# A change to a kernel

A Trainium2 kernel in raw Bass. Each change is traced through the code before it is run; then its result is given, and at the end why.

## The inputs

From the reference program:

~~~python
D_MODEL = 1024
BATCH = 1
SEQ = 256
DEPTH = 4
N_MIXERS = 3
N_A = (DEPTH + 2) // 3
N_B = (DEPTH + 1) // 3
N_C = DEPTH // 3
EPS = 1e-6
GM_CHUNK = 128
GM_GROUPS = 8
GM_INNER = 2 * D_MODEL
GM_GROUP_DIM = GM_INNER // GM_GROUPS
MLA_HEADS = 8
MLA_Q_RANK = D_MODEL // 4
MLA_KV_RANK = D_MODEL // 8
MLA_NOPE = 128
MLA_ROPE = 64
MLA_V = 128
ROPE_THETA = 10000.0
ATTN_BLOCK = 128
HG_HEADS = 8
HG_DK = 128
HG_DV = D_MODEL // HG_HEADS
HG_CHUNK = 64
FF_DIM = 2816
CONV_W = 3
DEPTH_2 = 2
D_MIX = D_MODEL
GROUP_DIM = 64
W_A = D_MIX // 4
W_SSD = D_MIX // 2
W_CONF = D_MIX - W_A - W_SSD
A_CONV = 3
SSD_HEAD_DIM = 64
SSD_HEADS = W_SSD // SSD_HEAD_DIM
SSD_GROUPS = 2
SSD_STATE = 128
SSD_CONV = 4
SSD_CHUNK = 128
SSD_XBC = W_SSD + 2 * SSD_GROUPS * SSD_STATE
CONF_KERNEL = 31
IN_COLS = 3 * W_A + W_SSD + SSD_XBC + SSD_HEADS + 2 * W_CONF
D_FF = ((8 * D_MODEL // 3 + 127) // 128) * 128
N_EXPERTS = 8
TOP_K = 2
D_FF_EXPERT = 7 * D_MODEL // 2
MOE_BLOCK = 128
EPS_2 = 1e-5
def setup_inputs(seed=0):
    out = dict(first_inputs(seed))
    for name, value in second_inputs(seed + 1).items():
        if name != "x":
            out[name + "_2"] = value
    return out
def setup_inputs(seed=0):
    import zlib
    import numpy as np
    out = dict(_drawn_inputs(seed))
    spreads = {}
    factors = {'conf_ln_g_2': 3.507,
     'conf_ln_b_2': 4.223,
     'norm_final_2': 8.125,
     'mla_q_norm_g': 3.006,
     'ssd_norm_w_2': 3.172,
     'norm_ffn_2': 2.934}
    for name, (base, spread) in spreads.items():
        noise = np.random.default_rng([zlib.crc32(name.encode()), seed]).standard_normal(out[name].shape)
        drawn = base * np.exp(spread * noise) if base else spread * noise
        out[name] = __import__('jax').numpy.asarray(drawn.astype(out[name].dtype))
    for name, factor in factors.items():
        out[name] = (out[name] * factor).astype(out[name].dtype)
    return out
~~~

## The kernel

This version passes the check below. Parts that the changes do not touch are left out, as marked.

~~~python
from contextlib import ExitStack
import concourse.bass as bass
from concourse import mybir
import numpy as np
F32 = mybir.dt.float32
I32 = mybir.dt.int32
ALU = mybir.AluOpType
ACT = mybir.ActivationFunctionType
AX_X = mybir.AxisListType.X
P = 128
TOK = 256
D = 1024
KD = D // P
DEPTH, DEPTH_2 = 4, 2
# ... lines 15 to 17 left out
GM_INNER, GM_GROUPS = 2048, 8
# ... lines 19 to 26 left out
EXPERTS, EF = 8, 3584
KE = EF // P
UNIT = 32
RANK_UNITS = [4, 3, 3, 3, 3, 3, 2]
RANKS = len(RANK_UNITS)
LOOP_UNITS = 2
MORE = [(0, 128), (0, 192), (1, 96), (1, 160), (1, 224), (2, 96), (2, 160), (3, 96), (4, 96), (6, 64)]
ENTRIES = EXPERTS + len(MORE)
UP_CHUNKS = [(4, 512), (4, 512), (4, 512), (2, 256)]
UP_SLOTS, DOWN_SLOTS = 14, 7
SLOTS = UP_SLOTS + DOWN_SLOTS
SLOT = 4096
LEVELS = [128, 64, 32, 16, 8, 4, 2, 1]
NEG = -1e30
RING = 4
SLAB_TILES = 16
ADA_TILES = 6 * D // P
# ... lines 44 to 49 stand in the diff
    "hg_in": (16, 16), "hg_o": (4, 16), "ff_up": (KF, 16), "ff_down": (16, KF // 2),
    "hy_in": (11, 16), "hy_out": (4, 16), "sw_up": (KF, 16), "sw_down": (16, KF // 2),
# ... lines 52 to 54 left out
    for kind, i in stages:
# ... lines 56 to 73 left out
def column_layout():
# ... lines 75 to 83 left out
    ]:
        at[name] = n
# ... lines 86 to 95 stand in the diff
        self.seen = {}
        self.made = 0
    def tick(self):
        self.made += 1
        return self.sem
    def own(self, eng):
        eng.wait_ge(self.sem, self.made)
    def wait(self, eng, n=1):
        self.seen[eng] = self.seen.get(eng, 0) + n
        eng.wait_ge(self.sem, self.seen[eng])
    def now(self, eng):
        return self.seen.get(eng, 0)
    def skip(self, eng, n):
        self.seen[eng] = self.seen.get(eng, 0) + n
def build(nc, ins, out, stages=STAGES):
# ... lines 111 to 115 left out
    with ExitStack() as ctx:
        def sb(name, shape, dt=F32):
            return ctx.enter_context(nc.sbuf_tensor(name, shape, dt))
        def sem(name):
            return ctx.enter_context(nc.semaphore(name))
        ring = sb("ring", [P, RING, SLAB_TILES * P])
        X = sb("X", [P, KD, TOK])
        H = sb("H", [P, KD, TOK])
        T = sb("T", [P, KD, TOK])
        C = sb("C", [P, 4, 2, TOK])
        A = sb("A", [P, 32, TOK])
        B = sb("B", [P, 64, TOK])
        R = sb("R", [P, TOK])
        S = sb("S", [P, 2, TOK])
        dg = sb("dg", [P, 2, P])
        U = sb("U", [P, KD, TOK + 4])
        dtw = sb("dtw", [P, KD * UNIT])
        posi = sb("posi", [P, TOK], I32)
        rt = sb("rt", [P, 6, 2, EXPERTS])
        vec = sb("vec", [P, NCOL])
        con = sb("con", [P, NCONST])
        mod = sb("mod", [P, DEPTH * 48])
        cact = sb("cact", [P, D])
        acol = sb("acol", [P, KD])
        gcol = sb("gcol", [P, KD])
        eps = sb("eps", [P, 2])
        wsbs = sb("wsbs", [P, 2 * GM_GROUPS * P])
        small = sb("small", [P, 64])
# ... lines 144 to 146 left out
        ps = [ctx.enter_context(nc.psum_tensor(f"ps{i}", [P, 512], F32)) for i in range(8)]
        ident = con[:, CONST["ident"]:CONST["ident"] + P]
        tri = con[:, CONST["tri"]:CONST["tri"] + P]
        negm = con[:, CONST["neg"]:CONST["neg"] + P]
        ones = con[:, CONST["ones"]:CONST["ones"] + P]
        fold = con[:, CONST["fold"]:CONST["fold"] + P]
        mean = con[:, CONST["mean"]:CONST["mean"] + P]
        ones_wide = con[:, CONST["ones"]:CONST["ones"] + TOK]
        def V(name, i=0, n=1):
            return vec[:, COL[name] + i:COL[name] + i + n]
        def sel(h):
            return con[:, CONST["sel"] + h * P:CONST["sel"] + (h + 1) * P]
# ... lines 159 to 169 stand in the diff
        slab_done = sem("slab_done")
        pe_done = Count(sem("pe_done"))
# ... lines 172 to 175 left out
        act_done = Count(sem("act_done"))
        act_pe = Count(sem("act_pe"))
        dve_act = Count(sem("dve_act"))
        dve_pe = Count(sem("dve_pe"))
        h_ready = Count(sem("h_ready"))
        sq_ready = Count(sem("sq_ready"))
        stat_done = Count(sem("stat_done"))
# ... lines 183 to 190 left out
        root_done = Count(sem("root_done"))
        diag_made = Count(sem("diag_made"))
        spread_done = Count(sem("spread_done"))
# ... lines 194 to 205 left out
        side_copied = sem("side_copied")
        side_added = sem("side_added")
# ... lines 208 to 213 stand in the diff
        hg_squared = Count(sem("hg_squared"))
        hg_gated = Count(sem("hg_gated"))
# ... lines 216 to 218 left out
        def norm_of(kind, i):
            fresh = kind == "final_2" or (kind, i) == ("gmlp", 0)
            if kind == "final_2":
                return fresh, None, COL["norm_final_2"], None, None
            if kind in ("hybrid", "swiglu", "moe"):
                return fresh, None, COL["norm_mix_2" if kind == "hybrid" else "norm_ffn_2"] + i * KD, None, None
            m = i * 48 + (24 if kind == "ffn" else 0)
            return fresh, m, COL["ffn_g" if kind == "ffn" else "mix_g"] + i * KD, m + KD, m + 2 * KD
# ... lines 227 to 263 left out
        flat_c = C[:, :, :, :].rearrange("p a b t -> p (a b t)")
# ... lines 265 to 292 left out
        before, total = {}, dict(freed)
# ... lines 294 to 301 left out
        before["moe"] = total
# ... lines 303 to 315 stand in the diff
                src = ins["w_" + name]
                s = 0
                if name == "hy_in":
                    sp.wait_ge(slab_done, g0 - RING)
                    sp.dma_start(dtw[:, :], ins["w_dt"][use]).then_inc(dt_ready, 16)
# ... lines 321 to 331 stand in the diff
                        for b in range(RING):
                            g = g0 + s + b
                            sp.wait_ge(slab_done, i * RING + (g - RING + 1))
# ... lines 335 to 340 stand in the diff
                    sp.dma_start(ring[:, g % RING, 0:tiles * P], src[use * n + t])\
                      .then_inc(w_ready[g % RING], 16)
            def expert(r, e):
                for n in range(SLOTS):
# ... lines 345 to 348 left out
                    if not isinstance(need, int) or need > 0:
                        sp.wait_ge(moe_used, need)
                    src = ins["w_moe_up"][e * UP_SLOTS + n] if n < UP_SLOTS else \
                        ins["w_moe_down"][e * DOWN_SLOTS + (n - UP_SLOTS)]
                    sp.dma_start(slot_of[b], src).then_inc(moe_ready[b], 16)
            sp.wait_ge(slab_done, slabs_before_moe)
            sp.wait_ge(plan_ready, 1)
            for r in range(RANKS):
                expert(r, sp.value_load(plan_i[0:1, r:r + 1], min_val=0, max_val=EXPERTS - 1))
            sp.wait_ge(plan_ready, 2)
            end = sp.value_load(plan_i[0:1, ENTRIES:ENTRIES + 1], min_val=EXPERTS, max_val=ENTRIES)
            with sp.Fori(RANKS, end) as r:
                expert(r, sp.value_load(plan_i[0:1, bass.ds(r, 1)], min_val=0, max_val=EXPERTS - 1))
            h_ready.wait(sp, h_total - KD)
            for m in range(4):
                h_ready.wait(sp, 2)
                sp.dma_start(out[:, 2 * m:2 * m + 2, :], H[:, 2 * m:2 * m + 2, :]).then_inc(out_done, 16)
# ... lines 366 to 372 stand in the diff
                buf, ready, _ = ada_place(q)
# ... lines 374 to 379 stand in the diff
                        pool.wait_ge(ada_used, ADA_FIRST + q - ADA_DEEP + 1)
                    buf, ready, _ = ada_place(q)
                    pool.dma_start(buf, ins["w_ada"][ADA_FIRST + q]).then_inc(ready, 16)
# ... lines 383 to 391 stand in the diff
            def bank_wait(sec, m, r=0):
                _, who = bank_uses(sec[0])
                pe.wait_ge({"act": free_act, "dve": free_dve}[who], r + (before[sec][who] + m - 3))
            def pair(bank, slot, src, n=TOK):
# ... lines 396 to 400 left out
            def pair_as_made(bank, slot):
                for j in range(2):
                    for k in range(KD):
                        if j == 0:
                            h_ready.wait(pe)
                        last = mm(bank[:, j * TOK:(j + 1) * TOK], ring[:, slot, k * 256 + j * P:k * 256 + j * P + P],
                                  H[:, k, :], start=(k == 0), stop=(k == KD - 1))
                return last
            def first_product(sec, shifted, sums):
                g0 = first_slab[sec]
                n = TOK + 1 if shifted else TOK
                slab_wait(g0)
# ... lines 413 to 470 left out
            def gemm_out(sec, src, tile_wait=None):
                g0 = first_slab[sec]
                for m in range(4):
# ... lines 474 to 478 left out
                    for j in range(2):
                        bank = ps[7][:, 0:TOK] if m == 3 and j else ps[m][:, j * TOK:(j + 1) * TOK]
                        for k in range(KD):
                            if tile_wait is not None and m == 0 and j == 0:
# ... lines 483 to 492 left out
            def token_sums(col, tiles, wait=lambda n: None, bank=6):
                for n, tile in enumerate(tiles):
                    wait(n)
                    for t in range(2):
                        last = mm(ps[bank][:, col + t:col + t + 1], tile[:, t * P:(t + 1) * P], mean[:, 0:1],
                                  start=n + t == 0, stop=n == len(tiles) - 1 and t == 1)
                return last
            def last_sums(m):
                for k in (2 * m, 2 * m + 1):
                    for t in range(2):
                        last = mm(ps[5][:, t:t + 1], U[:, k, t * P:(t + 1) * P], mean[:, 0:1],
                                  start=k + t == 0, stop=k == KD - 1 and t == 1)
                return last
            def spread_roots():
                diag_made.wait(pe)
                for t in range(2):
                    last = mm(ps[6][:, (2 + t) * P:(3 + t) * P], ones, dg[:, t, :], start=True, stop=True)
                last.then_inc(spread_done.sem, 1)
            def summed(bank=6):
                token_sums(0, [S[:, 0, :], T[:, 7, :]], lambda n: sq_ready.wait(pe), bank).then_inc(stat_done.sem, 1)
            def norm(kind, i):
                _, shift, _, _, _ = norm_of(kind, i)
                if kind == "moe":
                    return
# ... lines 517 to 528 stand in the diff
            def two_norms():
                def sums():
                    token_sums(0, [S[:, 0, :], T[:, 7, :]], lambda n: sq_ready.wait(pe))
                    sq_ready.wait(pe)
                    token_sums(2, [S[:, 1, :], T[:, 6, :]]).then_inc(stat_done.sem, 1)
                first_product(("hy_in", 0), False, sums)
            def gmlp(i):
# ... lines 536 to 545 stand in the diff
                        for k in range(KD):
# ... lines 547 to 553 stand in the diff
                for half in range(2):
                    last = mm(ps[4 + half][:, :], ones, wsbs[:, half * 512:half * 512 + 512], start=True, stop=True)
                last.then_inc(pe_done.sem, 1)
                for m in range(GM_GROUPS + 1, 2 * GM_GROUPS):
                    slab_wait(g0 + m)
                    bank_wait(sec, m)
                    pair(ps[m % 4], (g0 + m) % RING, H).then_inc(slab_done, 1)
# ... lines 561 to 576 left out
                gemm_deep(("gm_out", j), A, KG, 1, product_wait)
            def ffn(i):
# ... lines 579 to 584 left out
            def mla(i):
# ... lines 586 to 588 left out
                token_sums(2, [B[:, 2, :]]).then_inc(pe_done.sem, 1)
# ... lines 590 to 834 left out
            def moe(_):
# ... lines 836 to 884 left out
                def scatter(r, loop=False):
                    for m in range(4):
# ... lines 887 to 895 left out
                        last.then_inc(side_done, 1)
# ... lines 897 to 902 stand in the diff
                    for c, (slots, width) in enumerate(UP_CHUNKS):
# ... lines 904 to 957 left out
                for r in range(RANKS):
                    if r:
                        pe.wait_ge(side_copied, r * 3 + 1)
# ... lines 961 to 967 stand in the diff
            pe.wait_ge(con_ready, 16)
            run({"norm": norm, "two_norms": two_norms, "ada": lambda _: None, "gmlp": gmlp, "ffn": ffn, "mla": mla, "hgrn": hgrn,
                 "hybrid": hybrid, "swiglu": swiglu, "moe": moe})
# ... lines 971 to 976 stand in the diff
            first = S[:, :, :].rearrange("p a t -> p (a t)")
            def evac(sec, func, dst):
# ... lines 979 to 998 left out
            def root(dst, src, n, e=0):
                return af(dst, src, ACT.Sqrt, bias=eps[:, e:e + 1], scale=1.0 / n)
            def tiles(buf, m0=0):
# ... lines 1002 to 1011 stand in the diff
                            .then_inc(h_ready.sem, 1)
            def two_norms():
                stat_done.skip(act, 1)
                dve_act.wait(act)
                af(small[:, 24:26], small[:, 24:26], ACT.Sqrt)
                af(small[:, 28:30], small[:, 26:28], ACT.Sqrt, bias=eps[:, 1:2]).then_inc(root_done.tick(), 1)
# ... lines 1018 to 1023 stand in the diff
                if i == 0:
# ... lines 1025 to 1035 left out
                def gelu_u(m):
                    act.wait_ge(slab_done, g0 + GM_GROUPS + m + 1)
# ... lines 1038 to 1040 left out
                dve_act.wait(act)
                root(small[:, 20:22], small[:, 18:20], GM_INNER).then_inc(act_done.tick(), 1)
                dve_act.wait(act)
# ... lines 1044 to 1049 left out
            def ffn(i):
# ... lines 1051 to 1053 left out
                def one(m, b, i4):
# ... lines 1055 to 1059 left out
                    src = first if isinstance(m, int) and m == 0 else ps[b % 4]
                    for half in range(2):
                        c = m * 8 + (COL["ff_conv"] + i * KF * 8 + half * 4)
                        ins = af(C[:, b % 4, half, :], src[:, half * TOK:(half + 1) * TOK], ACT.Identity,
                                 bias=vec[:, bass.ds(c + 3, 1)], scale=vec[:, bass.ds(c + 2, 1)])
# ... lines 1065 to 1212 left out
            def hybrid(i):
                sec, g0 = ("hy_in", i), first_slab[("hy_in", i)]
                d0 = before[sec]["dve"]
                def last_taps(t, k0):
                    act.wait_ge(slab_done, g0 + t + 1)
                    for j in range(2):
                        w = COL["conv_ssd"] + (i * 8 + k0 + j) * 5
                        ins = af(B[:, 4 + k0 + j, :], ps[t % 4][:, j * TOK:(j + 1) * TOK], ACT.Identity,
                                 bias=vec[:, w + 4:w + 5], scale=vec[:, w + 3:w + 4])
# ... lines 1222 to 1260 left out
                for k in range(2):
                    ins = af(B[:, 62 + k, :], A[:, 2 + k, :], ACT.Silu, bias=V("conf_ln_b", i * 2 + k),
                             scale=V("conf_ln_g", i * 2 + k))
                ins.then_inc(act_pe.tick(), 1)
            def moe(_):
                dve_act.wait(act)
                pe_done.skip(act, 1)
                for t in range(2):
                    pe_done.wait(act, 3 if t else 1)
                    for n in (2 * t, 2 * t + 1):
                        ins = af(B[:, 8 + 2 * n:10 + 2 * n, :].rearrange("p a t -> p (a t)"), ps[n][:, :], ACT.Identity,
                                 scale=small[:, 24 + t:25 + t])
                ins.then_inc(act_pe.tick(), 1)
                dve_act.wait(act)
                af(small[:, 40:42], small[:, 38:40], ACT.Exp).then_inc(act_done.tick(), 1)
# ... lines 1276 to 1284 left out
                def expert(r, loop):
# ... lines 1286 to 1302 left out
                    for g in range(4):
                        for u in range(nu):
                            ins = af(y_slot[u * UNIT:(u + 1) * UNIT, g * TOK:(g + 1) * TOK],
                                     ps[4 + u // 2][g * UNIT:(g + 1) * UNIT, (u % 2) * TOK:(u % 2 + 1) * TOK], ACT.Copy)
                        ins.then_inc(y_done, 1)
                copy_gathered(0, units(0), gathered[0])
                for r in range(RANKS):
# ... lines 1310 to 1318 stand in the diff
        @block.vector
        def _(dve):
            tt, ts, stt = nc.vector.tensor_tensor, nc.vector.tensor_scalar, nc.vector.scalar_tensor_tensor
            def step(ins):
                ins.then_inc(dve_step.tick(), 1)
                dve_step.own(dve)
            def wide(ap, n):
                return ap.rearrange("p (o t) -> p o t", o=1).to_broadcast([P, n, TOK])
            def diagonals(dst, n, cols):
                each = cols.rearrange("p (n o) -> p n o", o=1).to_broadcast([P, n, P])
                return tt(dst, ident.rearrange("p (o c) -> p o c", o=1).to_broadcast([P, n, P]), each, ALU.mult)
            def square(k, n=2):
                xs = X[:, k:k + n, :]
                return tt(T[:, k:k + n, :], xs, xs, ALU.mult)
# ... lines 1333 to 1345 left out
            def u_tiles(nxt, k, n):
                for t in range(k, k + n):
                    if nxt[0] == "final_1":
                        col = V("norm_mix_2", t)
                    else:
                        _, shift, gain, _, _ = norm_of(*nxt)
# ... lines 1352 to 1354 left out
            def next_columns(nxt):
                _, shift, gain, scale, _ = norm_of(*nxt)
# ... lines 1357 to 1360 left out
            def residual(sec, per_bank, gated, nxt, between=lambda m: None, gain=None):
# ... lines 1362 to 1394 left out
                gather_squares(6, 1).then_inc(sq_ready.tick(), 1)
# ... lines 1396 to 1406 left out
                square(7, 1).then_inc(sq_ready.tick(), 1)
                if gain is not None:
                    step(times_gain(7, 1, gain))
                    tt(T[:, 6, :], X[:, 7, :], X[:, 7, :], ALU.mult).then_inc(sq_ready.tick(), 1)
# ... lines 1411 to 1423 left out
            def gate_columns(gate):
# ... lines 1425 to 1431 stand in the diff
                        stt(out=acol[:, :], in0=mod[:, scale:scale + KD], scalar=1.0, in1=vec[:, gain:gain + KD],
                            op0=ALU.add, op1=ALU.mult)
                    if gate < ADA_FIRST or gate >= ADA_TILES // 2:
                        gate_columns(gate)
                stat_done.skip(dve, 1)
                root_done.wait(dve)
                step(nc.vector.reciprocal(small[:, 24:26], small[:, 24:26]))
                diagonals(dg[:, :, :], 2, small[:, 24:26]).then_inc(diag_made.tick(), 1)
                spread_done.wait(dve)
                for k in range(KD):
# ... lines 1442 to 1448 left out
                    if shift is not None:
                        ins.then_inc(dve_act.tick(), 1)
                    else:
                        ins.then_inc(h_ready.sem, 1)
                if early(kind, i):
                    first_values(first_section(kind, i), shift is not None)
            def two_norms():
                stat_done.wait(dve)
# ... lines 1457 to 1459 left out
                tt(t, t, ps[6][:, 2:4], ALU.mult).then_inc(dve_act.tick(), 1)
                root_done.wait(dve)
# ... lines 1462 to 1464 left out
                diagonals(dg[:, :, :], 2, r).then_inc(diag_made.tick(), 1)
                spread_done.wait(dve)
                for k in range(KD):
                    tt(H[:, k, :], U[:, k, 0:TOK], ps[6][:, TOK:512], ALU.mult).then_inc(h_ready.sem, 1)
                first_values(("hy_in", 0), False)
            def ada_tile(w, n):
                return stt(out=w, in0=w, scalar=1.0, in1=cact[:, :], op0=ALU.mult, op1=ALU.mult,
                           accum_out=mod[:, n:n + 1])
            def ada_next(n):
                buf, ready, count = ada_place(n - ADA_FIRST)
                dve.wait_ge(ready, count)
                ada_tile(buf, n).then_inc(ada_used, 1)
            def ada_bias(lo, hi):
                dve.wait_ge(ada_used, hi)
# ... lines 1479 to 1501 stand in the diff
                step(ts(small[:, 16:18], small[:, 16:18], 1.0 / GM_INNER, None, ALU.mult))
# ... lines 1503 to 1510 left out
                ins.then_inc(dve_act.tick(), 1)
                pe_done.wait(dve)
                for g in range(GM_GROUPS):
                    for d in range(2):
                        ins = stt(out=sv_row[:, 2 * g + d, :], in0=ps[4 + g // 4][:, (g % 4) * P:(g % 4 + 1) * P],
                                  scalar=V("gm_ln_b", j * KG + 2 * g + d),
                                  in1=wsbs[:, (GM_GROUPS + g) * P:(GM_GROUPS + g + 1) * P], op0=ALU.mult, op1=ALU.add)
                step(ins)
# ... lines 1519 to 1525 stand in the diff
                        pe_done.wait(dve)
                        for d in range(2):
                            row = sv_row[:, 2 * g + d:2 * g + d + 1, :].to_broadcast([P, 2, P])
                            ins = stt(out=B[:, 16 + 2 * g + d, :].rearrange("p (c t) -> p c t", c=2),
                                      in0=ps[6 + g % 2][:, 2 * d * P:2 * (d + 1) * P].rearrange("p (c t) -> p c t", c=2),
                                      scalar=V("gm_ln_g", j * KG + 2 * g + d), in1=row, op0=ALU.mult, op1=ALU.add)
                        ins.then_inc(sv_free.tick(), 1)
                    sv_free.own(dve)
                    for m in range(2 * q, 2 * q + 2):
# ... lines 1535 to 1547 stand in the diff
                    src = S[:, :, :].rearrange("p a t -> p (a t)") if m == 0 else ps[m % 4]
                    dve.wait_ge(act_conv, i * KF + m + 1)
# ... lines 1550 to 1569 left out
                def between(m):
                    if i + 1 < DEPTH and m < 2:
                        for t in range(n + 40 + 4 * m, n + 44 + 4 * m):
                            ada_next(t)
                        if m == 1:
                            ada_bias(n, n + ADA_TILES)
# ... lines 1576 to 1888 left out
            def moe(_):
# ... lines 1890 to 1948 left out
                iota = con[:, CONST["iota"]:CONST["iota"] + P]
# ... lines 1950 to 1966 left out
                limit, live, nth = temp[:, 864:864 + nm], temp[:, 880:880 + nm], temp[:, 896:896 + nm]
# ... lines 1968 to 1972 left out
                base = con[:, CONST["base"]:CONST["base"] + nm]
# ... lines 1974 to 1990 left out
                def mult(r, c):
                    nu, half = units(r), UP_CHUNKS[c][1] // 2
                    def turn(u):
                        dve.wait_ge(h_made, units_before(r) * 4 + (c * nu + u + 1))
                        nc.vector.transpose(hidden_t(8 * c, u, half // UNIT), hidden[u][:, 0:half]).then_inc(h_turned, 1)
# ... lines 1996 to 2004 left out
                def add(r, loop=False):
                    dve.wait_ge(side_added, r * 4 + 1)
                    for m in range(4):
                        dve.wait_ge(side_done, r * 7 + (5 + m + 1))
                        xs = X[:, 2 * m:2 * m + 2, :].rearrange("p a t -> p (a t)")
                        tt(xs, xs, ps[7 - m % 2][:, :], ALU.add).then_inc(side_added, 1)
                        if loop:
                            dve.wait_ge(side_added, r * 4 + (m + 2))
# ... lines 2013 to 2018 stand in the diff
                    mult(r, 0)
# ... lines 2020 to 2029 left out
                end = dve.value_load(plan_i[0:1, ENTRIES:ENTRIES + 1], min_val=EXPERTS, max_val=ENTRIES)
# ... lines 2031 to 2038 left out
                dve.wait_ge(side_added, end * 4 + 1)
            nc.vector.memset(eps[:, 0:1], EPS).then_inc(eps_ready, 1)
            nc.vector.memset(eps[:, 1:2], EPS_2).then_inc(eps_ready, 1)
            nc.vector.memset(small[:, 47:48], 0.0).then_inc(side_added, 1)
# ... lines 2043 to 2049 stand in the diff
    v = np.ascontiguousarray(v).reshape(-1, P)
    return v.T
# ... lines 2052 to 2057 left out
def deep(w, tiles):
    parts = w.shape[0] // P // tiles
    return w.reshape(parts, tiles, P, 8, P).transpose(3, 0, 2, 1, 4).reshape(8 * parts, P, tiles * P)
def lay_out(v):
# ... lines 2062 to 2120 left out
    vectors = {
# ... lines 2122 to 2136 left out
        "rope_sign": np.concatenate([-np.ones(half), np.ones(half), np.zeros(64)]).astype(np.float32).reshape(P, 1),
        "router": f["moe_router_2"][0].reshape(KD, P, EXPERTS).transpose(1, 0, 2).reshape(P, KD * EXPERTS),
    }
# ... lines 2140 to 2154 stand in the diff
    a["spatial"] = np.concatenate([ws, bs], 2).transpose(1, 0, 2)
    a["x"] = f["x"][0].reshape(TOK, KD, P).transpose(2, 1, 0)
    a["positions"] = np.broadcast_to(f["positions"][0], (P, TOK))
# ... lines 2158 to 2165 left out
    ins = {k: nc.dram_tensor(k, x.shape, _mybir.dt.from_np(x.dtype), kind="ExternalInput").ap()
           for k, x in arrays.items()}
# ... lines 2168 to 2172 left out
~~~

## The check

Each version is built for the chip and then run in the instruction-level simulator with its race detector on. The run must end, and the outputs must be finite and agree with the reference within bounds. A version can fail by a data race, a semaphore race, a deadlock, NaN or inf, wrong values, a read of memory that it has not written, or a refusal by the build. The simulator fills memory that was never written with NaN and refuses most reads of bytes that still belong to an earlier tile.

## Change 1, to the kernel above

~~~diff
--- before.py
+++ after.py
@@ -44,6 +44,7 @@
 ADA_FIRST = 16
 ADA_RING = 4
 ADA_DEEP = 16
+FIRST_PARTS = [(0, 2), (2, 4), (4, 6), (6, 7), (7, 8)]
 SLABS = {
     "gm_in": (2 * GM_INNER // 256, 16), "gm_out": (8, 16),
     "mla_a": (3, 16), "mla_qb": (3, 16), "mla_kvb": (1, 16), "mla_o": (4, 16),
@@ -86,10 +87,12 @@
         n += cols
     return at, n
 COL, NCOL = column_layout()
-CONST = {"mask": 0, "ident": 8 * P, "tri": 9 * P, "neg": 10 * P, "ones": 11 * P, "sel": 13 * P,
-         "iota": 21 * P, "prior": 22 * P, "expert": 22 * P + 8, "base": 22 * P + 16, "nth": 22 * P + 26,
-         "mean": 22 * P + 36, "fold": 23 * P + 36}
+CONST = {"ident": 0, "ones": P, "mean": 3 * P, "tri": 4 * P, "mask": 5 * P, "neg": 13 * P, "sel": 14 * P,
+         "iota": 22 * P, "prior": 23 * P, "expert": 23 * P + 8, "base": 23 * P + 16, "nth": 23 * P + 26,
+         "fold": 23 * P + 36}
 NCONST = 24 * P + 36
+CONST_FIRST = 5 * P
+VEC_FIRST = DEPTH * 48 + DEPTH * KD
 class Count:
     def __init__(self, sem):
         self.sem = sem
@@ -159,11 +162,14 @@
         w_ready = [sem(f"w_ready{b}") for b in range(RING)]
         vec_ready = sem("vec_ready")
         con_ready = sem("con_ready")
+        vec_rest = sem("vec_rest")
+        con_rest = sem("con_rest")
+        w_first = [sem(f"w_first{n}") for n in range(len(FIRST_PARTS))]
         in_ready = sem("in_ready")
         c_ready = sem("c_ready")
         spatial_ready = sem("spatial_ready")
         positions_ready = sem("positions_ready")
-        ada_first = [sem(f"ada_first{n}") for n in range(ADA_FIRST // 2)]
+        ada_first = [sem(f"ada_first{k}") for k in range(KD)]
         ada_ready = [sem(f"ada_ready{n}") for n in range(ADA_DEEP)]
         ada_used = sem("ada_used")
         out_done = sem("out_done")
@@ -208,6 +214,7 @@
         put_done = sem("put_done")
         y_done = sem("y_done")
         last_squared = sem("last_squared")
+        last_summed = sem("last_summed")
         eps_ready = sem("eps_ready")
         sv_free = Count(sem("sv_free"))
         att_free = sem("att_free")
@@ -303,13 +310,21 @@
         slabs_before_moe = n
         @block.sync
         def _(sp):
-            sp.dma_start(vec[:, :], ins["vectors"]).then_inc(vec_ready, 16)
             sp.dma_start(cact[:, :], ins["c_rows"]).then_inc(c_ready, 16)
             sp.dma_start(X[:, :, :], ins["x"]).then_inc(in_ready, 16)
-            sp.dma_start(con[:, :], ins["constants"]).then_inc(con_ready, 16)
-            for n in range(ADA_FIRST // 2):
-                sp.dma_start(B[:, 8 * n:8 * n + 8, :].rearrange("p (q a) t -> p q (a t)", q=2),
-                             ins["w_ada"][2 * n:2 * n + 2].rearrange("q p k -> p q k")).then_inc(ada_first[n], 16)
+            sp.dma_start(vec[:, 0:VEC_FIRST], ins["vectors"][:, 0:VEC_FIRST]).then_inc(vec_ready, 16)
+            sp.dma_start(con[:, 0:CONST_FIRST], ins["constants"][:, 0:CONST_FIRST]).then_inc(con_ready, 16)
+            first_pairs = ins["w_ada"][0:ADA_FIRST].rearrange("(q k) p c -> k p q c", q=2)
+            parts = 0
+            for k in range(KD):
+                sp.dma_start(B[:, 8 * k:8 * k + 8, :].rearrange("p (q a) t -> p q (a t)", q=2), first_pairs[k])\
+                  .then_inc(ada_first[k], 16)
+                lo, hi = FIRST_PARTS[parts]
+                if hi == k + 1:
+                    sp.dma_start(ring[:, :, lo * 256:hi * 256],
+                                 ins["w_gm_in"][0:RING, :, lo * 256:hi * 256].rearrange("s p c -> p s c"))\
+                      .then_inc(w_first[parts], 16)
+                    parts += 1
             for name, use in order:
                 n, tiles = SLABS[name]
                 g0 = first_slab[(name, use)]
@@ -321,11 +336,13 @@
                 if (name, use) == ("gm_in", 1):
                     sp.dma_start(wsbs[:, :], ins["spatial"][:, 1, :]).then_inc(spatial_ready, 16)
                 if g0 == 0:
-                    for b in range(RING):
-                        sp.dma_start(ring[:, b, 0:tiles * P], src[use * n + b]).then_inc(w_ready[b], 16)
+                    sp.dma_start(flat_c, src[RING]).then_inc(w_ready[0], 16)
+                    for b in range(1, RING):
+                        sp.wait_ge(slab_done, b + 1)
+                        sp.dma_start(ring[:, b, 0:tiles * P], src[RING + b]).then_inc(w_ready[b], 16)
                     sp.dma_start(wsbs[:, :], ins["spatial"][:, 0, :]).then_inc(spatial_ready, 16)
-                    sp.dma_start(posi[:, :], ins["positions"]).then_inc(positions_ready, 16)
-                    s = RING
+                    sp.dma_start(vec[:, VEC_FIRST:NCOL], ins["vectors"][:, VEC_FIRST:NCOL]).then_inc(vec_rest, 16)
+                    s = 2 * RING
                 rounds = (n - s) // RING
                 if rounds > 1:
                     with sp.Fori(0, rounds) as i:
@@ -335,6 +352,9 @@
                             sp.dma_start(ring[:, g % RING, 0:tiles * P],
                                          src[i * RING + (use * n + s + b)]).then_inc(w_ready[g % RING], 16)
                     s += rounds * RING
+                if g0 == 0:
+                    sp.dma_start(con[:, CONST_FIRST:NCONST], ins["constants"][:, CONST_FIRST:NCONST]).then_inc(con_rest, 16)
+                    sp.dma_start(posi[:, :], ins["positions"]).then_inc(positions_ready, 16)
                 for t in range(s, n):
                     g = g0 + t
                     sp.wait_ge(slab_done, g - RING + 1)
@@ -366,7 +386,7 @@
             sp.wait_ge(out_done, 64)
         @block.gpsimd
         def _(pool):
-            pool.wait_ge(ada_used, ADA_FIRST // 2)
+            pool.wait_ge(slab_done, RING)
             for q in range(ADA_LATE):
                 if q >= ADA_RING:
                     pool.wait_ge(ada_used, ADA_FIRST + q - ADA_RING + 1)
@@ -374,6 +394,7 @@
                 pool.dma_start(buf, ins["w_ada"][ADA_FIRST + q]).then_inc(ready, 16)
             for i in range(DEPTH - 1):
                 pool.wait_ge(slab_done, first_slab[("ff_up", i)])
+                pool.wait_ge(ada_used, (i + 1) * ADA_TILES)
                 for n in range(ADA_TILES):
                     q = ADA_LATE + i * ADA_TILES + n
                     if n >= ADA_DEEP:
@@ -383,9 +404,8 @@
         @block.tensor
         def _(pe):
             mm = nc.tensor.matmul
-            ends = []
             def slab_wait(g, r=0):
-                pe.wait_ge(w_ready[g % RING], r * 16 + 16 * (g // RING + 1))
+                pe.wait_ge(w_ready[g % RING], r * 16 + 16 * (g // RING))
             def banks_back(sec):
                 pe.wait_ge(free_act, before[sec]["act"])
                 pe.wait_ge(free_dve, before[sec]["dve"])
@@ -517,12 +537,11 @@
                 if early(kind, i):
                     first_product(first_section(kind, i), shift is not None, summed)
                     return
-                if kind == "final_2":
-                    pe.wait_ge(last_squared, ends[0] * 4)
-                    last_sums(3).then_inc(stat_done.sem, 1)
-                elif norm_of(kind, i)[0]:
-                    token_sums(0, [T[:, k, :] for k in range(KD)], lambda n: sq_ready.wait(pe) if n % 2 == 0 else None)\
-                        .then_inc(stat_done.sem, 1)
+                if (kind, i) == ("gmlp", 0):
+                    sq_ready.wait(pe)
+                    token_sums(0, [T[:, k, :] for k in range(2)]).then_inc(stat_done.sem, 1)
+                elif kind == "final_2":
+                    pass
                 else:
                     summed()
                 spread_roots()
@@ -536,10 +555,22 @@
                 j = i // 3
                 sec, g0 = ("gm_in", j), first_slab[("gm_in", j)]
                 if i == 0:
-                    slab_wait(g0)
                     banks_back(sec)
-                    pair_as_made(ps[0], g0 % RING).then_inc(slab_done, 1)
-                for m in range(1, GM_GROUPS + 1):
+                    for k in range(KD):
+                        for n, (lo, _) in enumerate(FIRST_PARTS):
+                            if k == lo:
+                                pe.wait_ge(w_first[n], 16)
+                        h_ready.wait(pe)
+                        for b in range(RING):
+                            w = ring[:, b, k * 256:(k + 1) * 256]
+                            for t in range(2):
+                                a, v = (H[:, k, t * P:(t + 1) * P], w) if b else (w[:, t * P:(t + 1) * P], H[:, k, :])
+                                last = mm(ps[b][:, t * TOK:(t + 1) * TOK], a, v, start=(k + t == 0),
+                                          stop=(k == KD - 1 and t == 1))
+                            if k == KD - 1:
+                                last.then_inc(slab_done, 1)
+                for m in range(1 if i else RING, GM_GROUPS + 1):
+                    slab = flat_c if (i, m) == (0, RING) else ring[:, (g0 + m) % RING, :]
                     slab_wait(g0 + m)
                     bank_wait(sec, m)
                     for t in range(2):
@@ -547,7 +578,7 @@
                             if i and m == 1 and t == 0:
                                 h_ready.wait(pe)
                             last = mm(ps[m % 4][:, t * TOK:(t + 1) * TOK], H[:, k, t * P:(t + 1) * P],
-                                      ring[:, (g0 + m) % RING, k * 256:(k + 1) * 256],
+                                      slab[:, k * 256:(k + 1) * 256],
                                       start=(k == 0), stop=(k == KD - 1))
                     last.then_inc(slab_done, 1)
                 dve_pe.wait(pe)
@@ -897,6 +928,9 @@
                         if loop and m:
                             pe.wait_ge(last_squared, r * 4 + m)
                             last_sums(m - 1)
+                    if loop:
+                        pe.wait_ge(last_squared, r * 4 + 4)
+                        last_sums(3).then_inc(last_summed, 1)
                 def expert(r, hg, loop):
                     nu = units(r)
                     n = 0
@@ -961,7 +995,6 @@
                     expert(r, gathered[r % 2], False)
                 pe.wait_ge(plan_ready, 2)
                 end = pe.value_load(plan_i[0:1, ENTRIES:ENTRIES + 1], min_val=EXPERTS, max_val=ENTRIES)
-                ends.append(end)
                 with pe.Fori(RANKS, end) as r:
                     pe.wait_ge(side_copied, r * 3 + 2)
                     expert(r, gathered[RANKS % 2], True)
@@ -971,6 +1004,7 @@
         @block.scalar
         def _(act):
             af = nc.scalar.activation
+            ends = []
             def step(ins):
                 ins.then_inc(act_step.tick(), 1)
                 act_step.own(act)
@@ -1002,10 +1036,23 @@
                 return lambda m: buf[:, bass.ds(m * 2 + m0, 2), :].rearrange("p a t -> p (a t)")
             def norm(kind, i):
                 _, shift, _, _, _ = norm_of(kind, i)
-                stat_done.wait(act)
+                if kind == "final_2":
+                    act.wait_ge(last_summed, ends[0])
+                else:
+                    stat_done.wait(act)
                 af(small[:, 24:26], ps[5 if kind in ("moe", "final_2") else 6][:, 0:2], ACT.Sqrt, bias=eps[:, 0:1] if shift is not None else eps[:, 1:2])\
                     .then_inc(root_done.tick(), 1)
-                if shift is not None:
+                if (kind, i) == ("gmlp", 0):
+                    dve_act.wait(act)
+                    for k in range(KD):
+                        act.wait_ge(ada_used, 2 * k + 2)
+                        af(mod[:, k:k + 1], mod[:, k:k + 1], ACT.Identity, bias=V("ada_b", k))
+                        step(af(acol[:, k:k + 1], mod[:, KD + k:KD + k + 1], ACT.Identity, bias=gcol[:, k:k + 1],
+                                scale=V("mix_g", k)))
+                        dve_act.wait(act)
+                        af(H[:, k, :], T[:, k, :], ACT.Identity, bias=mod[:, k:k + 1], scale=acol[:, k:k + 1])\
+                            .then_inc(h_ready.sem, 1)
+                elif shift is not None:
                     for k in range(KD):
                         dve_act.wait(act)
                         af(H[:, k, :], T[:, k, :], ACT.Identity, bias=mod[:, shift + k:shift + k + 1])\
@@ -1018,6 +1065,9 @@
             def ada(_):
                 act.wait_ge(c_ready, 16)
                 af(cact[:, :], cact[:, :], ACT.Silu).then_inc(act_done.tick(), 1)
+                act.wait_ge(in_ready, 16)
+                af(T[:, 4:8, :], X[:, 4:8, :], ACT.Square).then_inc(act_done.tick(), 1)
+                act.wait_ge(vec_ready, 16)
             def gmlp(i):
                 j = i // 3
                 g0 = first_slab[("gm_in", j)]
@@ -1310,9 +1360,9 @@
                     expert(r, False)
                 act.wait_ge(plan_ready, 2)
                 end = act.value_load(plan_i[0:1, ENTRIES:ENTRIES + 1], min_val=EXPERTS, max_val=ENTRIES)
+                ends.append(end)
                 with act.Fori(RANKS, end) as r:
                     expert(r, True)
-            act.wait_ge(vec_ready, 16)
             act.wait_ge(eps_ready, 2)
             run({"norm": norm, "two_norms": two_norms, "ada": ada, "gmlp": gmlp, "ffn": ffn, "mla": mla, "hgrn": hgrn,
                  "hybrid": hybrid, "swiglu": swiglu, "moe": moe})
@@ -1425,7 +1475,7 @@
                 step(ts(gcol[:, :], mod[:, gate:gate + KD], 1.0, None, ALU.add))
             def norm(kind, i):
                 fresh, shift, gain, scale, gate = norm_of(kind, i)
-                if kind == "moe":
+                if kind == "moe" or (kind, i) == ("gmlp", 0):
                     return
                 if shift is not None:
                     if not early(kind, i):
@@ -1479,23 +1529,39 @@
                 step(tt(mod[:, lo:hi], mod[:, lo:hi], V("ada_b", lo, hi - lo), ALU.add))
             def ada(_):
                 dve.wait_ge(in_ready, 16)
-                for m in range(KD // 2):
-                    square(2 * m).then_inc(sq_ready.tick(), 1)
-                act_done.wait(dve)
-                for n in range(ADA_FIRST):
-                    dve.wait_ge(ada_first[n // 2], 16)
-                    ada_tile(B[:, 4 * n:4 * n + 4, :].rearrange("p a t -> p (a t)"), n).then_inc(ada_used, 1)
-                ada_bias(0, ADA_FIRST)
+                step(square(0, 4))
+                act_done.wait(dve, 2)
+                step(tt(T[:, 0:4, :], T[:, 0:4, :], T[:, 4:8, :], ALU.add))
+                tt(T[:, 0:2, :], T[:, 0:2, :], T[:, 2:4, :], ALU.add).then_inc(sq_ready.tick(), 1)
+                dve.wait_ge(vec_ready, 16)
+                stt(out=gcol[:, :], in0=V("ada_b", KD, KD), scalar=1.0, in1=V("mix_g", 0, KD), op0=ALU.add, op1=ALU.mult)\
+                    .then_inc(dve_act.tick(), 1)
+                for k in range(KD):
+                    dve.wait_ge(ada_first[k], 16)
+                    for q in range(2):
+                        ada_tile(B[:, 8 * k + 4 * q:8 * k + 4 * q + 4, :].rearrange("p a t -> p (a t)"), q * KD + k)\
+                            .then_inc(ada_used, 1)
+                    if k == 0:
+                        stat_done.skip(dve, 1)
+                        root_done.wait(dve)
+                        step(nc.vector.reciprocal(small[:, 24:26], small[:, 24:26]))
+                        diagonals(dg[:, :, :], 2, small[:, 24:26]).then_inc(diag_made.tick(), 1)
+                        spread_done.wait(dve)
+                    tt(T[:, k, :], X[:, k, :], ps[6][:, TOK:512], ALU.mult).then_inc(dve_act.tick(), 1)
             def gmlp(i):
                 j = i // 3
                 f0 = before[("gm_in", j)]["act"]
                 ws = wsbs[:, 0:GM_GROUPS * P].rearrange("p (g t) -> p g t", g=GM_GROUPS)
+                if i == 0:
+                    for n in range(ADA_FIRST, ADA_FIRST + 4):
+                        ada_next(n)
                 dve.wait_ge(spatial_ready, 16 * (j + 1))
                 tt(ws, ws, tri.rearrange("p (o t) -> p o t", o=1).to_broadcast([P, GM_GROUPS, P]), ALU.mult)\
                     .then_inc(dve_pe.tick(), 1)
                 if i == 0:
-                    for n in range(ADA_FIRST, ADA_TILES - 12):
+                    for n in range(ADA_FIRST + 4, ADA_FIRST + 8):
                         ada_next(n)
+                    dve.wait_ge(vec_rest, 16)
                 dve.wait_ge(free_act, f0 + GM_GROUPS + 1)
                 step(nc.vector.tensor_reduce(small[:, 16:18], small[:, 0:16].rearrange("p (t m) -> p t m", t=2),
                                              AX_X, ALU.add))
@@ -1519,7 +1585,9 @@
                 act_done.wait(dve)
                 nc.vector.reciprocal(small[:, 22:24], small[:, 20:22]).then_inc(dve_act.tick(), 1)
                 if i == 0:
-                    for n in range(ADA_TILES - 12, ADA_TILES - 4):
+                    ada_bias(ADA_FIRST, ADA_FIRST + 8)
+                    gate_columns(ADA_FIRST)
+                    for n in range(ADA_FIRST + 8, ADA_FIRST + 12):
                         ada_next(n)
                 for q in range(4):
                     for g in range(2 * q, 2 * q + 2):
@@ -1535,13 +1603,18 @@
                         dve.wait_ge(free_act, f0 + GM_GROUPS + m + 1)
                         tt(A[:, 2 * m:2 * m + 2, :], A[:, 2 * m:2 * m + 2, :], B[:, 16 + 2 * m:18 + 2 * m, :], ALU.mult)\
                             .then_inc(y_made.tick(), 1)
-                    if i == 0 and q < 2:
-                        ada_next(ADA_TILES - 4 + 2 * q)
-                        ada_next(ADA_TILES - 3 + 2 * q)
+                    if i == 0:
+                        ada_next(ADA_FIRST + 12 + 2 * q)
+                        ada_next(ADA_FIRST + 13 + 2 * q)
                 if i == 0:
-                    ada_bias(ADA_FIRST, ADA_TILES)
-                    gate_columns(ADA_FIRST)
-                residual(("gm_out", j), 2, True, ("ffn", i))
+                    dve.wait_ge(con_rest, 16)
+                def between(m):
+                    if i == 0 and m < 3:
+                        for n in range(ADA_FIRST + 20 + 4 * m, ADA_FIRST + 24 + 4 * m):
+                            ada_next(n)
+                        if m == 2:
+                            ada_bias(ADA_FIRST + 8, ADA_TILES)
+                residual(("gm_out", j), 2, True, ("ffn", i), between)
             def ffn(i):
                 sec = ("ff_up", i)
                 def one(m):
@@ -2013,6 +2086,7 @@
                             tt(U[:, 2 * m:2 * m + 2, 0:TOK], X[:, 2 * m:2 * m + 2, :], X[:, 2 * m:2 * m + 2, :], ALU.mult)\
                                 .then_inc(last_squared, 1)
                 nc.vector.memset(small[:, 46:47], 0.0).then_inc(last_squared, 4 * RANKS)
+                nc.vector.memset(small[:, 45:46], 0.0).then_inc(last_summed, RANKS)
                 for r in range(RANKS):
                     if r:
                         add(r - 1)
@@ -2043,7 +2117,6 @@
             for b in range(CREDIT):
                 nc.vector.memset(small[:, 48 + b:49 + b], 0.0).then_inc(free_act, 1)
                 nc.vector.memset(small[:, 56 + b:57 + b], 0.0).then_inc(free_dve, 1)
-            dve.wait_ge(vec_ready, 16)
             run({"norm": norm, "two_norms": two_norms, "ada": ada, "gmlp": gmlp, "ffn": ffn, "mla": mla, "hgrn": hgrn,
                  "hybrid": hybrid, "swiglu": swiglu, "moe": moe})
 def columns(v):
@@ -2140,15 +2213,16 @@
     assert [(n, COL[n]) for n in vectors] == list(COL.items())
     a["vectors"] = np.concatenate(list(vectors.values()), 1)
     s, t = np.arange(P)[:, None], np.arange(P)[None, :]
-    blocks = [(s // (2 * L) == t // (2 * L)) & (s // L % 2 == 0) & (t // L % 2 == 1) for L in LEVELS[1:]]
-    blocks += [s == t, s == t, s <= t, np.where(t <= s, 0.0, NEG), np.ones((P, TOK))]
+    blocks = [s == t, np.ones((P, TOK)), np.full((P, P), 1.0 / D), s <= t]
+    blocks += [(s // (2 * L) == t // (2 * L)) & (s // L % 2 == 0) & (t // L % 2 == 1) for L in LEVELS[1:]]
+    blocks += [s == t, np.where(t <= s, 0.0, NEG)]
     blocks += [np.broadcast_to(s == e, (P, P)) for e in range(8)]
     blocks += [np.broadcast_to(np.arange(P), (P, P))]
     blocks += [np.broadcast_to(EXPERTS - np.arange(EXPERTS), (P, EXPERTS))]
     blocks += [np.broadcast_to(np.arange(EXPERTS), (P, EXPERTS))]
     blocks += [np.broadcast_to(np.array([b for _, b in MORE]), (P, len(MORE)))]
     blocks += [np.broadcast_to(np.arange(1, len(MORE) + 1), (P, len(MORE)))]
-    blocks += [np.full((P, P), 1.0 / D), s % UNIT == t]
+    blocks += [s % UNIT == t]
     a["constants"] = np.concatenate([b.astype(np.float32) for b in blocks], 1)
     ws = f["gm_w_s"].transpose(0, 3, 1, 2).reshape(2, P, GM_GROUPS * P)
     bs = np.broadcast_to(f["gm_b_s"].reshape(2, 1, GM_GROUPS * P), (2, P, GM_GROUPS * P))
~~~

### Trace

1. The diff in order.
- `FIRST_PARTS` is new, `CONST` is reordered, and `CONST_FIRST` = 640 and `VEC_FIRST` = 192 + 32 = 224 are added.
- Semaphores `vec_rest`, `con_rest`, five `w_first` and `last_summed` are added; `ada_first` keeps eight.
- SP: vectors and constants are split. `w_ada` is loaded in pairs (k, 8+k) and slabs 0..3 in column parts. Slab 4 goes to `flat_c`, slabs 5..7 to ring slots 1..3.
- Pool: its first wait becomes `slab_done` >= 4, and a wait on `ada_used` is added per layer.
- PE: `slab_wait` drops one round. The first norm sums two tiles. gmlp 0 interleaves banks 0..3. The last sums move into the expert loop.
- ACT: squares of X[4:8], modulation columns, the first norm's affine, and the wait on `last_summed`.
- DVE: new `ada`, rescheduled ada tiles, `between` in gmlp, a memset of small[45], and the start wait on `vec_ready` removed.
- Host: constant blocks reordered.

2. Constants. Host blocks are ident (0), ones 2P (P), mean (3P), tri (4P), seven masks plus one identity (5P..13P), neg (13P), eight sel (14P..22P), iota (22P), then 8+8+10+10 columns to 23P+36, then fold. All agree with `CONST`, and the total 24P+36 is unchanged. Does anything read the second part early? The first norm and gmlp use ident, ones, mean and tri, all below 640. DVE waits `con_rest` before `residual`, whose `sq_ready` and later handoffs carry the order to PE and ACT.

3. Vectors. V("ada_b") and V("mix_g") must lie in columns 0..223. Their sizes match 192 + 32 exactly, but the order in `column_layout` is left out. DVE waits `vec_ready` before `gcol`; ACT waits it in `ada`. DVE waits `vec_rest` before the `gm_ln` columns. ACT's hidden gmlp lines may read vectors; the print does not show it.

4. First loads. For k=0 the rearrangement selects w_ada[0] and w_ada[8] into B[0:4] and B[4:8]; `ada_tile(..., q * KD + k)` writes mod 0 and 8. For k=7 it is tiles 7 and 15 in B[56:64]. The destination keeps partitions in dim 0, as the Trainium skill's DMA rules require. Ring parts are issued at k=1,3,5,6,7, with `parts` ending at 5. PE waits at lo = 0,2,4,6,7, so each k of all four slabs is covered before it is read.

5. Ring counts. Slabs 0..3 no longer increment `w_ready`. Slab 4 puts 16 on `w_ready[0]`, and the PE wait for g=4 is 16*(4//4)=16. Slab 8 brings 32 and g=8 waits 32; slab 15 waits 48 on slot 3, fed by slabs 7, 11 and 15.
- Can two DMAs share a count? Slab 8 is issued after `slab_done` >= 5, which follows PE's wait for slab 4.
- Slot 1 is overwritten at `slab_done` >= 2, after slab 1's last matmul. `rounds` = (16-8)//4 = 2, so s becomes 16.
- Does C hold 2048 floats? 4*2*256 does. Its next printed writer is ffn conv, much later. Could `ada_place` use C? Its body is left out; the old pool gate on consumed ada tiles is consistent with B.

6. Squares. DVE squares T[0:4] with a step, and ACT squares T[4:8]. After `act_done.wait(dve, 2)`, T[0:4] += T[4:8] with a step, then T[0:2] += T[2:4] raises `sq_ready` once. PE waits once and sums two tiles. `act_done` has two ticks and two seen. T[0] is rewritten only after stat_done, ACT's root and `root_done`, which follow PE's read.
- DVE reads ident without a `con_ready` wait. PE waits `con_ready` before its sums, and `root_done` carries that order.

7. First affine. `gcol` = (ada_b+1)*mix_g, and ACT makes acol = mod*mix_g + gcol = (1+mod+ada_b)*mix_g. That is the right gain, though mod 8..15 stays unbiased; the removed DVE norm was its printed reader.
- ACT waits `ada_used` 2k+2: 2 at k=0, 8 at k=3, 16 at k=7.
- `dve_act` gets 1+8 ticks against 1+8 waits. `step` waits on acol; the preceding mod write is earlier on ACT's strict FIFO.
- [P,1] scale and bias operands are legal for an ACTIVATE.

8. PE's interleaved product. Bank 0 uses weights stationary and H moving (256 columns); banks 1..3 use H halves stationary and 256 weight columns moving, matching the old layouts. Does t=1 lose its sum, with start only at k+t==0? The Trainium skill's PSUM rules say the first start clears the whole bank's bits, so t=1 at k=0 overwrites and later k accumulate; no second start clears t=0. Bank b is released with its own last matmul. ACT may read bank 0 while PE ends banks 1..3, which are different banks. Slab m=4 then has `bank_wait` before reusing bank 0.

9. Ada schedule. DVE uses 16..19, 20..23, then 24..27. The q loop takes 28..35, and `between` takes 36..39, 40..43, 44..47. All 32 appear once, and `ada_used` reaches 48. Bias ranges 16..24 and 24..48 do not overlap, and the gate at 16..23 is made after its bias.
- Pool's gate `slab_done` >= 4 implies H complete, hence `ada_used` 16, so the B tiles are consumed.
- Pool's added wait of 48 for i=0 is met in gmlp's residual before ffn asks for layer tiles; 96 is met in ffn 0's.
- Does `residual` form the next ffn's columns before between(2)? Those need mod 32..39 with bias. The body and the call site of `next_columns` are left out. The passing ffn completes its bias in between(1), so the column use cannot precede that call; whether it also follows call 2 is not printed.

10. SP progress. `vec_rest` and spatial are issued before the Fori, so DVE's statistics do not depend on the later loop. The Fori needs at most `slab_done` 12, whose PE work needs no `con_rest`. The circle does not close.

11. Final norm. In loop trip r, DVE's four squares raise `last_squared` to 4r+4 (32 at r=7). Does PE's new wait block its own producer? DVE's m=3 add needs `side_done` r*7+9, already incremented in that scatter trip. `last_summed` starts at 7 from DVE and gets one per trip, totalling `end`, exactly what ACT awaits; no partial mixture satisfies it. U is rewritten next trip only after later `side_done` increments from PE. ACT's bank 5 read follows the last sums, and PE's spread into bank 6 follows `diag_made`. DVE's `stat_done.skip` has no later waiter, so the missing increment is harmless. small[45] has no other printed user.

12. Weighing. No printed line gives a fault. The riskiest new access is slab 4 in `flat_c`, closed by `slab_wait(4)` at 16 and slab 8's wait of 5. The open points are the hidden place of `next_columns` against between(2), the vector column order and `ada_place`. The counts, the algebra and the banks all agree, so the forecast is that the version passes.

Verdict before the run: it passes the check (chance of passing: 80 in 100).

### Result

The version passed the check. It also gave the right result on a Trainium2 chip.

## Why change 1 passed

A near version failed with a semaphore race:

~~~text
SemaphoreRace: Pool (I-2530) increments semaphore 125:ada_ready0 from 128 to 144 and is not ordered after DVE (I-15935)'s wait for it >= 128, which can be met by Pool (I-2522) (incremented it to 128) and also by this update: on hardware the wait may pass after either.
~~~

From that version to this one (the hunks that bear on the fault; 9 others are left out):

~~~diff
--- before.py
+++ after.py
@@ -394,4 +395,5 @@
             for i in range(DEPTH - 1):
                 pool.wait_ge(slab_done, first_slab[("ff_up", i)])
+                pool.wait_ge(ada_used, (i + 1) * ADA_TILES)
                 for n in range(ADA_TILES):
                     q = ADA_LATE + i * ADA_TILES + n
~~~

The weakest place is the handover of `ada_ready` from Pool's first ring to its deep one. The change moves ada tiles 36 to 47 into `between(m)` inside gmlp's `residual`. DVE waits for tile 44 only in `between(2)`. Before, all these tiles were taken ahead of `residual`.

The near version lacks `pool.wait_ge(ada_used, (i + 1) * ADA_TILES)`. Its deep loop starts on `slab_done` alone, and its own `ada_used` wait begins only at `n >= ADA_DEEP`, so the first 16 DMAs carry none. Eight uses of `ada_ready0` bring it to 128. With a ring of 4 these are likely q = 0, 4, ..., 28, and the last is tile 44. The next, q = 32, makes it 144. `ada_place` is left out, so this mapping is inferred. Pool reaches q = 32 once `ada_used` is 44 (from q = 31) and `slab_done` is met; neither shows that DVE has passed its wait of 128, or that the DMA of tile 44, which brings the count to 128, has completed.

The added wait for 48 can pass only after tiles 44 to 47 are consumed.

The message gives part of the checker's rule: an increment ordered after the ones that the wait counted is also safe, and here it is ordered after neither. The Trainium skill's DMA page gives the chip's: with two DMAs in flight on one semaphore, early engine completions of the second can fill the first's count, so DVE could read a tile that has not fully landed. The near version on a chip: not run.

The trace in hindsight. The forecast was right. One clause is false and does not touch the result: step 10 says that DVE's statistics do not depend on the later loop. They wait for `free_act` at `f0 + GM_GROUPS + 1`, which needs slab 8, and SP issues slab 8 in the first trip of that Fori. That trip needs only `slab_done` 5 to 8, so the circle still does not close. Step 9 came closest to the fault: it recounted tiles 36 to 47 in `between` and `ada_used` reaching 48, but tested Pool's added wait only for whether it can be met. It never asked what that wait prevents. Step 5 asked whether two DMAs can share a count for `w_ready` alone, and step 12 named `flat_c` as the riskiest access. The real risk was thus closed only in part. Steps 3, 5 and 9 rested on left-out lines: `column_layout`, `ada_place` and the call site of `next_columns`. The pass shows no fault from any of them that the check or the chip run exposed.

To carry over. When the consumers of a DMA ring are moved later, check for each reused completion semaphore that its next DMA is issued only after the consumer's wait for the previous count, or after the DMAs which that wait counts have completed, above all where one ring hands over to another whose first DMAs carry no wait.
